# A change to a kernel

A Trainium2 kernel in raw Bass. Each change is traced through the code before it is run; then its result is given, and at the end why.

## The inputs

From the reference program:

~~~python
D_MODEL = 1024
BATCH = 1
SEQ = 512
DEPTH = 2
GRID_W = 64
CTX_LEN = 256
EPS = 1e-6
F_MIN = 1e-6
A_HEAD_DIM = 128
A_HEADS = D_MODEL // (2 * A_HEAD_DIM)
A_WIDTH = A_HEADS * A_HEAD_DIM
HGRN_CHUNK = 64
B_GROUPS = 4
B_WIDTH = D_MODEL - A_WIDTH
B_GROUP_DIM = B_WIDTH // B_GROUPS
B_CHUNK = 128
EV_IN = 5 * A_WIDTH + 2 * B_WIDTH
C_WIDTH = D_MODEL // 4
C_GROUPS = 4
C_GROUP_DIM = C_WIDTH // C_GROUPS
MLA_V_DIM = 128
MLA_HEADS = (D_MODEL - C_WIDTH) // MLA_V_DIM
MLA_NOPE = 128
MLA_ROPE = 64
MLA_QK = MLA_NOPE + MLA_ROPE
Q_LORA = 384
KV_LORA = 256
OD_IN = C_WIDTH + Q_LORA + KV_LORA + MLA_ROPE
ROPE_THETA = 10000.0
ATTN_BLOCK = 128
D_FF = 2816
CONV_W = 3
HEAD_DIM = 64
MIX_WIDTH = D_MODEL
A_HEADS_2 = MIX_WIDTH // 2 // HEAD_DIM
A_PATTERNS = ((128, 1), (512, 4), (2048, 16))
B_HEADS = MIX_WIDTH // 2 // (2 * HEAD_DIM)
C_HEADS = MIX_WIDTH // HEAD_DIM
C_KV_HEADS = C_HEADS // 4
C_HALF_WINDOW = 128
Q_BLOCK = 128
A_WIDTH_2 = A_HEADS_2 * HEAD_DIM
def setup_inputs(seed=0):
    out = dict(first_inputs(seed))
    for name, value in second_inputs(seed + 1).items():
        if name != "x":
            out[name + "_2"] = value
    return out
def setup_inputs(seed=0):
    import zlib
    import numpy as np
    out = dict(_drawn_inputs(seed))
    spreads = {}
    factors = {'ctx': 6.542,
     'norm_mix_w': 7.765,
     'norm_ffn_w': 6.514,
     'ev_onorm_w': 8.0,
     'ev_vnorm_w': 8.0,
     'ev_bs': 3.59,
     'od_qa_norm_w': 8.0,
     'od_w_qb': 2.852,
     'od_kva_norm_w': 8.0,
     'od_q_norm_w': 8.0,
     'od_k_norm_w': 8.0,
     'ffn_conv_b': 8.0,
     'ada_b_2': 4.487,
     'norm_g_2': 5.438,
     'diff_lq1_2': 8.0,
     'diff_lk1_2': 8.0,
     'diff_lq2_2': 8.0,
     'diff_lk2_2': 8.0,
     'diff_subln_g_2': 8.0,
     'c_sink_2': 5.434}
    for name, (base, spread) in spreads.items():
        noise = np.random.default_rng([zlib.crc32(name.encode()), seed]).standard_normal(out[name].shape)
        drawn = base * np.exp(spread * noise) if base else spread * noise
        out[name] = jnp.asarray(drawn.astype(out[name].dtype))
    for name, factor in factors.items():
        out[name] = (out[name] * factor).astype(out[name].dtype)
    return out
~~~

## The kernel

This version passes the check below. Parts that the changes do not touch are left out, as marked.

~~~python
from contextlib import ExitStack
import itertools
import numpy as np
import concourse.bass as bass
from concourse import mybir
F32 = mybir.dt.float32
F32R = mybir.dt.float32r
U32 = mybir.dt.uint32
ALU = mybir.AluOpType
ACT = mybir.ActivationFunctionType
AX = mybir.AxisListType
P = 128
D = 1024
KT = D // P
S = 512
CTX = 256
T = S + CTX
SEGS = [(0, S), (S, CTX)]
FF = 2816
FT = FF // P
# ... lines 21 to 39 left out
    at, out = 0, {}
# ... lines 41 to 54 left out
    up1=(2 * FT, D), down1=(FT, D), winE=(32, D), woutE=(8, D), winC=(20, D), woutC=(8, D),
)
SPLIT_BEFORE, _n = {}, 0
for _name, (_k, _) in SPLIT.items():
    SPLIT_BEFORE[_name] = _n
    _n += _k
B8 = tuple(range(8))
B5 = tuple(range(5))
V_RUNS = dict(
    win0=((6, 2, 4, 256, 12, 6),), win1=((6, 2, 4, 256, 12, 6),), wmlp=((2, 2, 4, 256, 4, 6), (4, 2, 4, 256, 7, 6)),
    winE=((8, 4, 2, 512, 8, 4), (20, 4, 2, 512, 20, 4)), winC=((10, 2, 4, 256, 10, 4),),
# ... lines 66 to 71 left out
SUMS = dict(
    adaT=(FIRST_MODS, (4, 5)), n0=(4, (0, 1, 2, 3)), win0=(19, B5), hgS0=(30, B5), hgK0=(14, (5,)), hgU0=(12, (6,)), ro0=(5, (5, 6)),
# ... lines 74 to 86 stand in the diff
    total, out = [0] * n_rings, {}
    for name, row in table.items():
# ... lines 89 to 94 left out
def bank_use(stage, k, loops=0):
# ... lines 96 to 105 left out
ADDED = ("n0", "n1", "n3", "n5", "n6")
PAIRED = (("n2", 0), ("n4", 0))
# ... lines 108 to 113 stand in the diff
BANDED_ORDER = [8 * a + r + 4 * x for a in range(2) for r in range(4) for x in range(2)]
class Step:
    def __init__(self, eng, sem):
        self.eng, self.sem, self.n = eng, sem, 0
    def mark(self, ins):
        self.n += 1
        ins.then_inc(self.sem, 1)
        return self.n
    def link(self, ins):
        self.eng.wait_ge(self.sem, self.mark(ins))
    def settle(self):
        if self.n:
            self.eng.wait_ge(self.sem, self.n)
# ... lines 127 to 133 left out
def two_blocks(nc, dram, out):
    with ExitStack() as ctx:
        def sb(name, *shape):
            return ctx.enter_context(nc.sbuf_tensor(name, [P, *shape], F32))
        def sem(name):
            return ctx.enter_context(nc.semaphore(name))
        ps = ctx.enter_context(nc.psum_tensor("ps", [P, 8, 512], F32))
        const, vecs = sb("const", CONST_N), sb("vecs", VECS_N)
        with nc.sbuf_tensor("residual_rounded", [P, KT * T], F32R) as place:
            XBR = place[:]
        XB = sb("XB", KT * T)
        mod = sb("mod", 2, 48, 2)
        mod2 = sb("mod2", 2, 24)
# ... lines 147 to 149 left out
        small = sb("small", 96)
        with nc.sbuf_tensor("squares_rounded", [P, NSQ, S], F32R) as place:
# ... lines 152 to 157 left out
        with nc.sbuf_tensor("added_rounded", [P, T], F32R) as place:
            SAR = place[:]
        SA = sb("SA", T)
        ARENA = 27292
        RING, HB = NSLOT * SLOT, KT * T
        def parts(name, at, *shape):
            with nc.sbuf_tensor(f"{name}_before", [P, at], F32), nc.sbuf_tensor(name, [P, *shape], F32R) as place:
                assert at + int(np.prod(shape)) <= RING + HB + ARENA
            return place[:]
# ... lines 167 to 175 stand in the diff
        IN_W0 = parts("in_parts_w0", ARENA_AT + WK_AT, 7, S)
        IN_R = parts("in_parts_r", ARENA_AT + WK_AT + 7 * S, 14, S)
# ... lines 178 to 203 left out
        def carve(*shapes, at=0):
            views = []
            for shape in shapes:
                n = int(np.prod(shape))
                v = arena[:, at:at + n]
                if len(shape) > 1:
                    names = [f"d{i}" for i in range(len(shape))]
                    v = v.rearrange(f"p ({' '.join(names)}) -> p {' '.join(names)}",
                                    **dict(zip(names[1:], shape[1:])))
                views.append(v)
# ... lines 214 to 219 stand in the diff
        def tiles(flat, at, k, n):
# ... lines 221 to 225 left out
        bank_full = [sem(f"bank_full{b}") for b in B8]
        bank_free = [sem(f"bank_free{b}") for b in B8]
# ... lines 228 to 234 left out
        t_ready = sem("t_ready")
        h_hi, h_even, h_odd = sem("h_hi"), sem("h_even"), sem("h_odd")
        y_out = sem("y_out")
# ... lines 238 to 243 stand in the diff
        ada_row = sem("ada_row")
        x_in = sem("x_in")
        raw_full, raw_spent, down_spent = ([sem(f"{x}{p}") for p in range(2)] for x in ("raw_full", "raw_spent", "down_spent"))
# ... lines 247 to 251 left out
        def bank_ap(stage, k):
            return ps[:, bank_use(stage, k)[0], :]
        def open_bank(eng, stage, k, loops=0):
            b, used = bank_use(stage, k, loops)
            if not (isinstance(used, int) and used == 0):
                eng.wait_ge(bank_free[b], used)
            return ps[:, b, :]
        def sums_done(ins, stage, k):
            ins.then_inc(bank_full[bank_use(stage, k)[0]], 1)
        def await_sums(eng, stage, k, loops=0):
            b, used = bank_use(stage, k, loops)
            eng.wait_ge(bank_full[b], used + 1)
            return ps[:, b, :]
        def taken(ins, stage, k):
            ins.then_inc(bank_free[bank_use(stage, k)[0]], 1)
        def await_taken(eng, stage, k, loops=0):
            b, used = bank_use(stage, k, loops)
            eng.wait_ge(bank_free[b], used + 1)
        def await_all_taken(eng, stage, n=None):
            n = SUMS[stage][0] if n is None else n
            for k in range(max(0, n - len(SUMS[stage][1])), n):
                await_taken(eng, stage, k)
        def split_use(stage, k, pairs=0):
            n = SPLIT_BEFORE[stage] + k
            return n % 2, pairs + n // 2
        def load_split(eng, stage, k, row, pairs=0):
            p, used = split_use(stage, k, pairs)
            if not (isinstance(used, int) and used == 0):
                eng.wait_ge(raw_spent[p], used)
            L = SPLIT[stage][1]
            eng.dma_start(RAW[p][:, 0:L], dram[stage][row]).then_inc(raw_full[p], 16)
# ... lines 283 to 288 left out
        def down_sum(stage, m, s):
            x, y = divmod(m, KT // 2)
            return SUMS[stage][0] // 2 * x + (KT // 2 + y // 2 if s else y)
        def down_uses(stage, x, i):
            return DOWN_BEFORE[stage] + RUN // 2 * x + i + 1
        def v_chunk(stage, k):
            unended = 0
            for x, runs in V_RUNS.items():
                for run in runs:
                    first, n = run[0:2]
                    if x == stage and first <= k < first + n:
# ... lines 300 to 309 stand in the diff
                if c == RUN - 1:
# ... lines 311 to 317 stand in the diff
                await_sums(eng, stage, LAST_SUM[stage](k))
        def split_hi(stage, k, pairs=0, spent=None):
            p, used = split_use(stage, k, pairs)
            nc.scalar.wait_ge(raw_full[p], (used + 1) * 16)
            if spent:
                await_spent(nc.scalar, *spent)
            elif before(stage, k):
                await_spent(nc.scalar, *before(stage, k))
            L = SPLIT[stage][1] if k < SPLIT[stage][0] else D
            nc.scalar.activation(WH[p][:, 0:L], RAW[p][:, 0:L], ACT.Copy).then_inc(w_hi, 1)
        def split_lo(stage, k, pairs=0):
            p, _ = split_use(stage, k, pairs)
            L = SPLIT[stage][1]
            nc.gpsimd.wait_ge(w_hi, 2 * pairs + (SPLIT_BEFORE[stage] + k + 1))
            nc.gpsimd.tensor_tensor(WL[p][:, 0:L], RAW[p][:, 0:L], WH[p][:, 0:L].bitcast(F32), ALU.subtract)\
                .then_inc(raw_spent[p], 1)
        def await_parts(eng, stage, k, pairs=0):
            p, used = split_use(stage, k, pairs)
            eng.wait_ge(raw_spent[p], used + 1)
            return WH[p], WL[p]
# ... lines 338 to 364 left out
        def add_pairs(stage, k, tiles_):
            for j in tiles_:
                nc.gpsimd.wait_ge(sq_ready, square_no(stage, k, j) + 1)
                a, b = (square_at(stage, k, x) for x in (j - 1, j))
                nc.gpsimd.tensor_tensor(b, a, b, ALU.add).then_inc(sq_pair, 1)
# ... lines 370 to 377 left out
        def spread_sum(stage, k):
            return (stage, k) if stage == "nqk" else (stage, k + batch_of(stage, k) + 1)
# ... lines 380 to 395 left out
        def square(stage, k, j):
            to = square_place(nc.scalar, stage, k, j)
            nc.scalar.activation(to, ITEMS[stage][k][0][j], ACT.Square).then_inc(sq_ready, 1)
# ... lines 399 to 414 left out
        def mean(pe, stage, k, some=None):
# ... lines 416 to 484 left out
        def scale_tile(stage, k, j, tick=None):
# ... lines 486 to 496 left out
        def scale(stage, k):
            for j in range(len(ITEMS[stage][k][0])):
                scale_tile(stage, k, j)
        def await_scaled(eng, stage, k, j):
            if j == KT - 1:
                await_taken(eng, *spread_sum(stage, k))
            else:
                eng.wait_ge(t_ready, (KT - 1) * (PARTED[stage] + k) + j + 1)
        def shift_even(stage, k):
            _, _, _, dsts, shifts, _, _ = ITEMS[stage][k]
# ... lines 507 to 515 stand in the diff
                    ins = nc.scalar.activation(dsts[j], dsts[j], ACT.Identity, bias=shifts[j])
                ins.then_inc(h_hi, 1)
        def even_low(stage, k, j):
            _, _, _, dsts, shifts, highs, lows = ITEMS[stage][k]
# ... lines 520 to 522 left out
        def odd_low(stage, k, j):
            _, _, _, dsts, _, highs, lows = ITEMS[stage][k]
            nc.gpsimd.wait_ge(h_hi, KT * (PARTED[stage] + k) + j + 1)
            nc.gpsimd.tensor_tensor(lows[j], dsts[j], highs[j].bitcast(F32), ALU.subtract).then_inc(h_odd, 1)
        def scale_parted(stage, k):
            if stage != "n0":
                invert(stage, k)
            for j in range(KT + 2):
                if j < KT:
                    scale_tile(stage, k, j)
                if j >= 2 and j % 2 == 0:
                    even_low(stage, k, j - 2)
# ... lines 535 to 540 stand in the diff
                x = X[s]
# ... lines 542 to 559 left out
        def split_features(pe, stage, c, sums, g, kt, width, src, segs, ready=None, loops=0, pairs=0):
# ... lines 561 to 609 left out
        def h_parts(norm):
            lo = LOW[LOW_AT[norm]]
            return lambda s, k: (HH[s][:, k, :], lo[s][:, k, :])
# ... lines 613 to 615 left out
        def h_there(pe, norm):
            return lambda s, k: pe.wait_ge(h_odd if k % 2 else h_even, (KT // 2) * (PARTED[norm] + s) + k // 2 + 1)
# ... lines 618 to 661 left out
        VSQ, = carve((24, P), at=4 * T)
# ... lines 663 to 668 stand in the diff
        hg_e = sem("hg_e")
# ... lines 670 to 682 left out
        STEPS = hgrn_steps()
# ... lines 684 to 729 left out
        G_BEFORE = (0, FT)
# ... lines 731 to 738 stand in the diff
            (2, S), (3, S), (2, T), (1, T), (6, S), (3, S), (6, T), (6, 6, P), (3, T), (3, 6, P), (S,), (S,))
# ... lines 740 to 763 left out
        (E_QA, E_KA, E_VA, E_QB, E_KB, E_VB, E_G, E_SP, E_T, E_BIAS) = carve(
            (4, S), (4, S), (4, 4, P), (4, S), (4, S), (4, 4, P), (8, S), (6, S), (2, 2, 4, P), (2, 2 * 896))
        (C_Q, C_K, C_V, C_G) = carve((8, S), (2, S), (4, 2, P), (8, S))
# ... lines 767 to 796 left out
        ITEMS = dict(
            n0=modulated(0, 0, (0, 1), "n0"), ro0=readout_items(0), ro1=readout_items(1), n1=modulated(0, 1, (0, 1), "n1"),
            n2=modulated(1, 0, (0, 1), "n2"), nlat=lat_items(), nqk=qk_items(), n3=modulated(1, 1, (0,), "n3"),
            n4=modulated2(0, "n4"), nB=subln_items(), n5=modulated2(1, "n5"), n6=final_items(),
        )
# ... lines 802 to 804 left out
        def means(pe, stage):
            before = ()
            for batch in batches(stage):
                for k in batch:
                    mean(pe, stage, k)
                for k in before:
                    spread(pe, stage, k)
                before = batch
            for k in before:
                spread(pe, stage, k)
# ... lines 815 to 829 left out
        def _(sp):
# ... lines 831 to 870 left out
            def tables(kind, pairs):
                for p in pairs:
                    pp = PAIRS_BEFORE[kind] + p
                    if pp >= 2:
                        k2 = kind if p >= 2 else "a" if kind == "b" else "b"
                        p2 = pp - 2 - PAIRS_BEFORE[k2]
                        await_taken(sp, k2 + "S", 8 * p2 + 7)
                    sp.dma_start(E_BIAS[:, pp % 2, 0:BIAS_PAIR[kind]], dram["bias_" + kind][p])\
                        .then_inc(e_bias[pp % 2], 16)
            for stage, (n, _) in SPLIT.items():
# ... lines 881 to 886 stand in the diff
                if n % 2:
# ... lines 888 to 900 stand in the diff
                    tables("a", range(2, 4))
# ... lines 902 to 912 left out
        def _(pe):
# ... lines 914 to 1045 left out
            def project_out(stage, hi, lo, segs, before):
                g = 0
                for c in range(KT):
                    g = split_features(pe, stage, c, stage, g, KT, P,
                                       lambda s, k: (seg_of(hi, k, s), seg_of(lo, k, s)), segs,
                                       ready=(lambda s, k: pe.wait_ge(y_lo, before + k + 1)) if c == 0 else None)
# ... lines 1052 to 1061 stand in the diff
                        wh, wl = await_parts(pe, down, k, pairs)
                        pe.wait_ge(g_lo, 2 * pairs + (G_BEFORE[l] + k + 1))
# ... lines 1064 to 1082 left out
                        if not stop:
                            ins.then_inc(down_spent[p], 1)
# ... lines 1085 to 1088 left out
                    with pe.Fori(0, RUN // 2 - 1) as i:
# ... lines 1090 to 1106 stand in the diff
                    mean(pe, "nlat", 0)
# ... lines 1108 to 1111 left out
            for c in range(9):
                split_features(pe, "qb", c, "qb", c, 3, P, lambda s, k: (QLH[:, k, :], QLL[:, k, :]), (0,),
                               ready=(lambda s, k: pe.wait_ge(lat_lo, k + 1)) if c == 0 else None)
# ... lines 1115 to 1201 left out
            for u in range(24 + 3):
# ... lines 1203 to 1207 left out
                    m_values(u - 3)
# ... lines 1209 to 1223 stand in the diff
                Q, K, VT = dict(a=(E_QA, E_KA, E_VA), b=(E_QB, E_KB, E_VB), c=(C_Q, C_K, C_V))[kind]
# ... lines 1225 to 1284 left out
            attention("a")
# ... lines 1286 to 1298 stand in the diff
            means(pe, "n6")
        @block.scalar
        def _(act):
            A = nc.scalar.activation
            act.wait_ge(const_in, 32)
            act.wait_ge(cs_ready, 1)
            A(cs[:, :, 0], V("c"), ACT.Silu).then_inc(cs_ready, 1)
# ... lines 1306 to 1454 left out
            def ffn(l, segs, after):
# ... lines 1456 to 1468 stand in the diff
                        p = split_use(down, RUN * x + c)[0]
                        A(GS[:, p, 0, :, 0:width], inner_pair(c, width, i), ACT.Copy).then_inc(g_hi, 1)
# ... lines 1471 to 1474 left out
                    if x:
                        load_table(ROOT)
                        for j in range(KT // 2):
                            await_taken(act, down, down_sum(down, j, 0))
                            square(after, 0, j)
                    with act.Fori(0, RUN // 2 - 1) as i:
                        for c in range(2, 4):
                            split_hi(down, RUN * x + c, i, (down, RUN * x + c - 2, i))
# ... lines 1483 to 1488 stand in the diff
                load_table(ROOT)
                for k in range(KT):
                    split_hi(stage, k + 2) if k + 2 < KT else after and split_hi(after, k + 2 - KT)
# ... lines 1492 to 1510 stand in the diff
            dst = [M_C[:, 0, :], M_C[:, 1, :]] + [M_QL[:, k, :] for k in range(3)]
            dst += [seg_of(M_KV, k, s) for k in range(2) for s in range(2)] + [seg_of(M_PE, 0, s) for s in range(2)]
# ... lines 1513 to 1522 stand in the diff
                if g == 1:
                    for j in range(NSQ, KT):
                        await_taken(act, "down0", down_sum("down0", j, 1))
# ... lines 1526 to 1602 left out
            await_all_taken(act, "mL")
# ... lines 1604 to 1621 stand in the diff
                    taken(A(E_G[:, g - 24, :], bank[:, :], ACT.Silu), "winE", g)
                elif dst[g]:
                    bank = await_sums(act, "winE", g)
# ... lines 1625 to 1654 left out
            await_all_taken(act, "bL")
            load_table(ROOT)
            roots("nB")
# ... lines 1658 to 1665 stand in the diff
                bank = await_sums(act, "winC", g)
                if g < 10:
                    to, scale = (C_Q[:, g, :], 0.125) if g < 8 else (C_K[:, g - 8, :], 1.0)
# ... lines 1669 to 1678 left out
        def _(pool):
# ... lines 1680 to 1737 left out
            parted = dict(up0="n1", winM="n2", up1="n3", winE="n4", winC="n5")
            for stage, (n, _) in SPLIT.items():
                if stage in ("win0", "win1", "wmlp"):
                    continue
                first = 0
                if stage in parted:
# ... lines 1744 to 1755 stand in the diff
                if stage == "kvb":
                    for c in range(2):
                        split_lo(stage, c)
                    await_all_taken(pool, "qb")
# ... lines 1760 to 1790 left out
        def _(dve):
# ... lines 1792 to 1982 left out
            def add_out(stage, segs, scalar, norm):
                for k in range(KT + 1):
# ... lines 1985 to 1990 left out
                                  stage, g)
# ... lines 1992 to 2010 stand in the diff
                            STT(FA[:, c, a + 1:a + n], bank[:, 0:n - 1], cw[:, bass.ds(i * 2 + c, 1)],
                                FA[:, c, a + 1:a + n], ALU.mult, ALU.add).then_inc(ffn_tap[c], 1)
# ... lines 2013 to 2026 stand in the diff
                        dve.wait_ge(g_hi, i * 2 + (G_BEFORE[l] + RUN * x + c + 1))
                        TT(GS[:, p, 1, :, 0:width], inner_pair(c, width, i), GS[:, p, 0, :, 0:width].bitcast(F32),
                           ALU.subtract).then_inc(g_lo, 1)
                    for c in range(2):
                        g_low(c)
                    with dve.Fori(0, RUN // 2 - 1) as i:
# ... lines 2033 to 2038 stand in the diff
                        for y in range(KT // 2):
                            m = KT // 2 * x + y
                            u = down_sum(down, m, s)
                            bank = await_sums(dve, down, u)[:, (y % per) * n:(y % per + 1) * n]
# ... lines 2043 to 2048 stand in the diff
                    TT(lo[:, k, :], y[:, k, 0:n], hi[:, k, :].bitcast(F32), ALU.subtract).then_inc(y_lo, 1)
            y_low(Y, YH0, YL0, T, 0)
            dve.wait_ge(x_in, 64)
# ... lines 2052 to 2060 stand in the diff
            for k in range(3):
# ... lines 2062 to 2122 left out
                    m_inverse((u - 5) // 4)
# ... lines 2124 to 2131 stand in the diff
                    taken(nc.vector.tensor_copy(v[:, j, :, :], bank[:, :].rearrange("p (q n) -> p q n", n=P)),
# ... lines 2133 to 2206 left out
            await_all_taken(dve, "winE")
# ... lines 2208 to 2210 left out
            await_all_taken(dve, "nB")
            TT(HL[:, 4:8, :], HL[:, 4:8, :], E_G[:, 4:8, :], ALU.mult).then_inc(y_ready, 1)
# ... lines 2213 to 2218 stand in the diff
                                            bank[:, :].rearrange("p (t q n) -> p t q n", t=2, q=2)), "winC", 10 + j)
            step.link(TS(SINKS, V("sink"), -1.0, None, ALU.mult))
            await_all_taken(dve, "winC")
# ... lines 2222 to 2275 left out
    pairs = lambda x: x.reshape(-1, 2, P, x.shape[-1]).transpose(0, 2, 1, 3).reshape(-1, P, 2 * x.shape[-1])
# ... lines 2277 to 2294 left out
        down = a["ffn_w_down"][l].reshape(FT, P, D)
# ... lines 2296 to 2314 left out
        for first, n, per, width, _, _ in runs:
# ... lines 2316 to 2356 left out
~~~

## The check

Each version is built for the chip and then run in the instruction-level simulator with its race detector on. The run must end, and the outputs must be finite and agree with the reference within bounds. A version can fail by a data race, a semaphore race, a deadlock, NaN or inf, wrong values, a read of memory that it has not written, or a refusal by the build. The simulator fills memory that was never written with NaN and refuses most reads of bytes that still belong to an earlier tile. The race detector takes semaphore waits and drains, with what follows from them, as order. Queue order serves between TensorE's matmuls and transposes, except in the row-tile case below; on another engine it does not order a compute instruction's write after an earlier compute instruction's read, whatever the distance. It also counts as data races, when nothing orders them, two engines on one PSUM bank and 32-partition quadrant, reads included; two matmuls from different row tiles of one tiling mode into one bank and quadrant; and two Pool instructions in which different Q7 cores both read or both write the same 16 partitions, the cores being counted from each operand's start partition. A wait on an engine's compute instruction covers its earlier compute instructions. Most reads of SBUF or PSUM bytes last written under another tensor's name are refused, padding included.

## Change 1, to the kernel above

~~~diff
--- before.py
+++ after.py
@@ -74,13 +74,13 @@
     win1=(19, B5), hgS1=(30, B5), hgK1=(14, (5,)), hgU1=(12, (6,)), ro1=(5, (5, 6)),
     wmlp=(14, B5), sv=(8, B8), wout0=(16, B8),
     n1=(4, B8), up0=(88, B8), down0=(12, B8),
-    n2=(4, (5, 6, 7)), winM=(11, B5), nlat=(6, (5, 6, 7)), qb=(9, B8), ropek=(1, (7,)), kvb=(24, B5), nqkM=(2, (5,)), nqk=(21, (6, 7)),
+    n2=(4, (5, 6)), n2d=(2, (7, 4)), winM=(11, B5), nlat=(6, (5, 6, 7)), qb=(9, B8), ropek=(1, (7,)), kvb=(24, B5), nqkM=(2, (5,)), nqk=(21, (6, 7)),
     fa=(4, (0, 1, 2, 3)), ropeq=(3, (0, 1, 2)), fb=(2, (3, 4)),
     mS=(24, (0, 2)), mT=(24, (4,)), mV=(6, (6,)), mL=(6, (7,)), woutM=(8, B8),
-    n3=(2, B8), up1=(44, (0, 1, 2, 3)), down1=(8, B8),
-    n4=(2, B8), winE=(32, B8), aS=(32, (0, 1, 2, 3)), aT=(32, (4, 5)), aV=(4, (6,)), aL=(4, (7,)),
+    n3=(2, (6, 7)), n3d=(2, (4, 5)), up1=(44, (0, 1, 2, 3)), down1=(8, B8),
+    n4=(2, (2, 3)), n4d=(2, (4, 5)), winE=(32, B8), aS=(32, (0, 1, 2, 3)), aT=(32, (4, 5)), aV=(4, (6,)), aL=(4, (7,)),
     bS=(32, (0, 1, 2, 3)), bT=(16, (4, 5)), bV=(4, (6,)), bL=(4, (7,)), nB=(5, B8), woutE=(8, B8),
-    n5=(2, B8), winC=(20, B8), cS=(64, (0, 1, 2, 3)), cT=(64, (4, 5)), cV=(8, (6,)), cL=(8, (7,)), woutC=(8, B8),
+    n5=(2, (6, 7)), n5d=(2, (4, 5)), winC=(20, B8), cS=(64, (0, 1, 2, 3)), cT=(64, (4, 5)), cV=(8, (6,)), cL=(8, (7,)), woutC=(8, B8),
     n6=(2, B8),
 )
 def uses(table, n_rings, ring):
@@ -108,6 +108,9 @@
 BATCHED = dict(ro0=(range(4),), ro1=(range(4),), nlat=(range(5),), nqk=(range(9), range(9, 21)), nB=(range(4),))
 RS_COLS = 48
 PARTED = dict(n0=0, n1=2, n2=4, n3=6, n4=7, n5=8)
+DEFERRED = dict(n2="winM", n3="up1", n4="winE", n5="winC")
+U_HALF = S // 2 + 2
+U_SIZE = KT * 2 * U_HALF
 PAIRS = dict(a=4, b=4, c=8)
 PAIRS_BEFORE = dict(a=0, b=4, c=8)
 UNITS_BEFORE = dict(a=0, b=16, c=32)
@@ -167,9 +170,12 @@
         H_AT, ARENA_AT = RING, RING + HB
         WHR, WLR = parts("w_high", 2 * D, 2, D), parts("w_low", 4 * D, 2, D)
         HH = (parts("h_high", H_AT, KT, S), parts("h_ctx_high", H_AT + KT * S, KT, CTX))
-        LOW_AT = dict(n1=24 * T, n2=15 * T, n3=24 * T, n4=32 * S, n5=32 * S)
+        LOW_AT = dict(n1=24 * T, n2=15 * T, n3=24 * T, n4=32 * S + 64, n5=32 * S + 64)
         LOW = {at: (parts(f"h_low{at}", ARENA_AT + at, KT, S), parts(f"h_ctx_low{at}", ARENA_AT + at + KT * S, KT, CTX))
                for at in sorted(set(LOW_AT.values()))}
+        U_AT = dict(n2=(24 * T, 24 * T + U_SIZE), n3=(16 * S, 16 * S + U_SIZE), n4=(24 * S, 32 * S + 64 + KT * S),
+                    n5=(16 * S, 16 * S + U_SIZE))
+        UNS = {x: [parts(f"unscaled{x}{j}", ARENA_AT + at, KT, 2, U_HALF) for j, at in enumerate(ats)] for x, ats in U_AT.items()}
         YH0, YL0 = (parts(f"y{x}_both", ARENA_AT + x * KT * T, KT, T) for x in (1, 2))
         YH, YLo = (parts(f"y{x}", ARENA_AT + x * KT * S, KT, S) for x in (0, 1))
         WK_AT = 18 * T
@@ -214,6 +220,7 @@
                 at += n
             assert at <= ARENA, at
             return views
+        ROW = SA[:, 0:S]
         XL = XB[:, 0:KT * S].rearrange("p (k n) -> p k n", k=KT)
         XC = XB[:, KT * S:].rearrange("p (k n) -> p k n", k=KT)
         X, H = (XL, XC), (HL, HC)
@@ -238,6 +245,7 @@
         h_ready = sem("h_ready")
         lb_step = sem("lb_step")
         out_done = sem("out_done")
+        u_hi, u_lo, u_row = sem("u_hi"), sem("u_lo"), sem("u_row")
         ada_early = [sem(f"ada_early{u}") for u in range(2 * FIRST_MODS)]
         ada_full = [sem(f"ada_full{c}") for c in range(ADA_SLOTS)]
         ada_half, ada_sums = sem("ada_half"), sem("ada_sums")
@@ -300,10 +308,10 @@
                         return run, k - first, k == first + n - 1, unended + k - first
                     unended += n - 1
             return None
-        def await_spent(eng, stage, k, pairs=0):
+        def await_spent(eng, stage, k, pairs=None):
             if stage[:2] == "up":
                 ns = SUMS[stage][0] // (2 * FT)
-                eng_loops = (FT // 2 - 1) if isinstance(pairs, int) and pairs == 0 else pairs
+                eng_loops = FT // 2 - 1 if pairs is None else pairs
                 await_sums(eng, stage, ns * (k % 4) + ns - 1, eng_loops)
             elif stage[:4] == "down":
                 x, c = divmod(k, RUN)
@@ -311,7 +319,7 @@
                     await_sums(eng, stage, SUMS[stage][0] // 2 * (x + 1) - 1)
                 else:
                     p = split_use(stage, k)[0]
-                    eng.wait_ge(down_spent[p], down_uses(stage, x, pairs + c // 2))
+                    eng.wait_ge(down_spent[p], down_uses(stage, x, (0 if pairs is None else pairs) + c // 2))
             elif v_chunk(stage, k) and not v_chunk(stage, k)[2]:
                 eng.wait_ge(v_spent, v_chunk(stage, k)[3] + 1)
             else:
@@ -507,9 +515,11 @@
             for j in range(0, KT, 2):
                 nc.scalar.wait_ge(h_even, KT // 2 * (PARTED[stage] + k) + j // 2 + 1)
                 nc.scalar.activation(dsts[j], dsts[j], ACT.Identity, bias=shifts[j]).then_inc(h_ready, 1)
-        def shift_high(stage, k):
+        def shift_high(stage, k, between=None):
             _, _, _, dsts, shifts, highs, _ = ITEMS[stage][k]
             for j in range(KT):
+                if between and j == 4:
+                    between()
                 await_scaled(nc.scalar, stage, k, j)
                 ins = nc.scalar.activation(highs[j], dsts[j], ACT.Identity, bias=shifts[j])
                 if j % 2:
@@ -535,6 +545,74 @@
         def odd_lows(stage, k):
             for j in range(1, KT, 2):
                 odd_low(stage, k, j)
+        def u_base(norm):
+            return (KT + 1) * list(DEFERRED).index(norm)
+        def u_shifts(norm):
+            at = dict(n2=mod[:, 1, 0:KT, 0:1], n3=mod[:, 1, 24:24 + KT, 0:1], n4=mod2[:, 0, 0:KT].unsqueeze(2),
+                      n5=mod2[:, 1, 0:KT].unsqueeze(2))
+            return at[norm].to_broadcast([P, KT, 2])
+        def halves(x):
+            return x.rearrange("p (b n) -> p b n", b=2)
+        def u_high(norm, tiles_):
+            srcs, _, gains = ITEMS[norm][0][0:3]
+            for k in tiles_:
+                if k == 0:
+                    nc.scalar.activation(UNS[norm][0][:, :, 0, S // 2:U_HALF], u_shifts(norm), ACT.Copy).then_inc(u_hi, 1)
+                nc.scalar.activation(UNS[norm][0][:, k, :, 0:S // 2], halves(srcs[k]), ACT.Identity, scale=gains[k])\
+                    .then_inc(u_hi, 1)
+        def u_low(norm, tiles_):
+            srcs, _, gains = ITEMS[norm][0][0:3]
+            for k in tiles_:
+                if k == 0:
+                    nc.vector.wait_ge(u_hi, u_base(norm) + 1)
+                    nc.vector.tensor_tensor(UNS[norm][1][:, :, 0, S // 2:U_HALF], u_shifts(norm),
+                                            UNS[norm][0][:, :, 0, S // 2:U_HALF].bitcast(F32), ALU.subtract).then_inc(u_lo, 1)
+                nc.vector.wait_ge(u_hi, u_base(norm) + k + 2)
+                nc.vector.scalar_tensor_tensor(UNS[norm][1][:, k, :, 0:S // 2], halves(srcs[k]), gains[k],
+                                               UNS[norm][0][:, k, :, 0:S // 2].bitcast(F32), ALU.mult, ALU.subtract)\
+                    .then_inc(u_lo, 1)
+        def row_copy(norm):
+            bank = await_sums(nc.scalar, *spread_sum(norm, 0))
+            nc.scalar.activation(ROW, bank[:, :], ACT.Copy).then_inc(u_row, 1)
+        def unscaled_sums(pe, norm, x, between):
+            stage, (uh, ul) = DEFERRED[norm], UNS[norm]
+            wh, wl = await_parts(pe, stage, x)
+            banks = open_bank(pe, norm + "d", x), open_bank(pe, stage, x)
+            for k in range(KT):
+                if x == 0:
+                    pe.wait_ge(u_lo, u_base(norm) + k + 2)
+                cols = slice(k * P, (k + 1) * P)
+                for j, (w, u) in enumerate(((wh, uh), (wh, ul), (wl, uh))):
+                    begin, end = k == 0 and j == 0, k == KT - 1 and j == 2
+                    second = nc.tensor.matmul(banks[0][:, 0:S // 2], w[:, cols], u[:, k, 1, 0:S // 2], start=begin, stop=end)
+                    first = nc.tensor.matmul(banks[1][:, 0:U_HALF], w[:, cols], u[:, k, 0, :], start=begin, stop=end)
+                if k == KT - 1:
+                    sums_done(second, norm + "d", x)
+                    sums_done(first, stage, x)
+                for at, what in between:
+                    if at == k:
+                        what()
+        def unscaled_two(pe, norm):
+            if (norm, 0) in PAIRED:
+                unscaled_sums(pe, norm, 0, [(KT - 1, lambda: mean(pe, norm, 0, range(KT // 2 + 1, KT, 2)))])
+                unscaled_sums(pe, norm, 1, [(4, lambda: spread(pe, norm, 0))])
+            else:
+                unscaled_sums(pe, norm, 0, [(5, lambda: mean(pe, norm, 0))])
+                unscaled_sums(pe, norm, 1, [(1, lambda: spread(pe, norm, 0))])
+        def shift_col(x):
+            return small[:, 88 + x:89 + x]
+        def times_row(step, norm, x, to):
+            stage = DEFERRED[norm]
+            a, b = await_sums(nc.vector, stage, x), await_sums(nc.vector, norm + "d", x)
+            nc.vector.wait_ge(u_row, list(DEFERRED).index(norm) + 1)
+            step.mark(nc.vector.tensor_copy(shift_col(x), a[:, S // 2:S // 2 + 1]))
+            step.mark(nc.vector.tensor_tensor(to[:, 0:S // 2], a[:, 0:S // 2], ROW[:, 0:S // 2], ALU.mult))
+            taken(nc.vector.tensor_tensor(to[:, S // 2:S], b[:, 0:S // 2], ROW[:, S // 2:S], ALU.mult), norm + "d", x)
+            step.settle()
+            await_taken(nc.vector, norm + "d", x)
+        def scaled_sums(step, norm, x, to, scale_):
+            times_row(step, norm, x, to)
+            taken(nc.vector.tensor_scalar(to, to, shift_col(x), scale_, ALU.add, ALU.mult), DEFERRED[norm], x)
         def modulated(l, which, segs, parts_of):
             items = []
             for s in segs:
@@ -663,6 +741,7 @@
         VB4 = VB.rearrange("p (t q) n -> p t q n", q=4)
         ssq, rsq = small[:, 8:32], small[:, 32:56]
         G, FA = carve((FT, T), (2, T))
+        GATE, = carve((S,), at=24 * T + KT * S)
         hg_q = sem("hg_q")
         hg_g = sem("hg_g")
         hg_b = sem("hg_b")
@@ -731,8 +810,9 @@
         DOWN_BEFORE = dict(down0=0, down1=RUN - 1)
         def inner_pair(c, width, i=0):
             flat = G.rearrange("p k n -> p (k n)")
-            two = flat[:, bass.ds(i * (4 * T) + c * 2 * T, 2 * T)] if not isinstance(i, int) else flat[:, c * 2 * T:(c + 1) * 2 * T]
-            return two.rearrange("p (k n) -> p k n", k=2)[:, :, 0:width]
+            n = 2 * width
+            two = flat[:, bass.ds(i * (2 * n) + c * n, n)] if not isinstance(i, int) else flat[:, c * n:(c + 1) * n]
+            return two.rearrange("p (k n) -> p k n", k=2)
         ffn_tap = [sem("ffn_tap0"), sem("ffn_tap1")]
         ffn_silu = [sem("ffn_silu0"), sem("ffn_silu1")]
         (M_C, M_QL, M_KV, M_PE, M_QN, M_QP, M_KN, M_V, M_P, M_T, M_COS, M_SIN) = carve(
@@ -881,6 +961,13 @@
                 if stage in ("win0", "win1", "wmlp"):
                     continue
                 first = 2 if stage in ("woutE", "woutC") else 0
+                if stage == "winE":
+                    with sp.Fori(0, 4) as i:
+                        for k in range(2):
+                            load_split(sp, stage, k, i * 2 + k, i)
+                    await_sums(sp, "winE", 1)
+                    tables("a", range(2))
+                    first = 8
                 with sp.Fori(first // 2, n // 2) as i:
                     for k in range(2):
                         load_split(sp, stage, k, i * 2 + k, i)
@@ -888,13 +975,11 @@
                     load_split(sp, stage, n - 1, n - 1)
                 if stage == "winM":
                     await_all_taken(sp, "down0")
+                    await_sums(sp, "winM", 1)
                     for name, to in (("cos", M_COS), ("sin", M_SIN)):
                         sp.dma_start(to, dram[name]).then_inc(m_tab, 16)
                     for name, to in (("cc", M_CC), ("dft", M_DFT)):
                         sp.dma_start(to, dram[name]).then_inc(m_dft, 16)
-                if stage == "down1":
-                    await_all_taken(sp, "up1")
-                    tables("a", range(2))
                 if stage == "winE":
                     for k in range(2):
                         load_split(sp, "woutE", k, k)
@@ -1052,10 +1137,15 @@
             def ffn(l, segs, norm, after):
                 up, down = f"up{l}", f"down{l}"
                 ns = len(segs)
-                with pe.Fori(0, FT // 2) as i:
+                if norm in DEFERRED:
+                    unscaled_two(pe, norm)
+                    for c in range(2, 4):
+                        split_features(pe, up, c, up, ns * c, KT, P, h_parts(norm), segs,
+                                       ready=h_there(pe, norm) if c == 2 else None)
+                with pe.Fori(norm in DEFERRED, FT // 2) as i:
                     for c in range(4):
                         split_features(pe, up, c, up, ns * c, KT, P, h_parts(norm), segs, loops=i, pairs=2 * i,
-                                       ready=h_there(pe, norm) if c == 0 else None)
+                                       ready=h_there(pe, norm) if c == 0 and norm not in DEFERRED else None)
                 for x in range(2):
                     def hidden(c, pairs, start, stop):
                         k = RUN * x + c
@@ -1090,17 +1180,15 @@
                         for c in range(2, 4):
                             hidden(c, i, False, False)
                     hidden(RUN - 1, 0, False, True)
-                mean(pe, after, 0, range(KT // 2 + 1, KT, 2))
             project_out("wout0", YH0, YL0, (0, 1), 0)
             means(pe, "n1")
             ffn(0, (0, 1), "n1", "n2")
-            spread(pe, "n2", 0)
-            g = 0
-            for c in range(8):
+            unscaled_two(pe, "n2")
+            mean(pe, "n2", 1)
+            g = 2
+            for c in range(2, 8):
                 g = split_features(pe, "winM", c, "winM", g, KT, P, h_parts("n2"), (0,) if c < 5 else (0, 1),
-                                   ready=h_there(pe, "n2") if c in (0, 5) else None)
-                if c == 1:
-                    mean(pe, "n2", 1)
+                                   ready=h_there(pe, "n2") if c in (2, 5) else None)
                 if c == 2:
                     spread(pe, "n2", 1)
                 if c == 5:
@@ -1209,15 +1297,14 @@
                 if u >= 6 and u % 4 == 2:
                     m_norms((u - 6) // 4)
             project_out("woutM", YH, YLo, (0,), 8)
-            means(pe, "n3")
             ffn(1, (0,), "n3", "n4")
-            spread(pe, "n4", 0)
-            for c in range(32):
+            unscaled_two(pe, "n4")
+            for c in range(2, 32):
                 if c // 4 in (2, 5):
                     split_values(pe, "winE", c, h_tok_parts("n4"))
                 else:
                     split_features(pe, "winE", c, "winE", c, KT, P, h_parts("n4"), (0,),
-                                   ready=h_there(pe, "n4") if c == 0 else None)
+                                   ready=h_there(pe, "n4") if c == 2 else None)
             await_all_taken(pe, "winE")
             def attention(kind):
                 n = 4 * PAIRS[kind]
@@ -1286,13 +1373,13 @@
             attention("b")
             means(pe, "nB")
             project_out("woutE", YH, YLo, (0,), 16)
-            means(pe, "n5")
-            for c in range(20):
+            unscaled_two(pe, "n5")
+            for c in range(2, 20):
                 if c in (10, 11):
                     split_values(pe, "winC", c, h_tok_parts("n5"))
                 else:
                     split_features(pe, "winC", c, "winC", c, KT, P, h_parts("n5"), (0,),
-                                   ready=h_there(pe, "n5") if c == 0 else None)
+                                   ready=h_there(pe, "n5") if c == 2 else None)
             await_all_taken(pe, "winC")
             attention("c")
             project_out("woutC", YH, YLo, (0,), 24)
@@ -1456,13 +1543,20 @@
                 up, down = f"up{l}", f"down{l}"
                 ns = len(segs)
                 width = sum(SEGS[s][1] for s in segs)
-                with act.Fori(0, FT // 2) as i:
+                def gate_pair(c, i, ahead_=True):
+                    if ahead_:
+                        split_hi(up, 2 * c + 2, 2 * i, (up, 2 * c, i))
+                    for x in range(ns):
+                        await_taken(act, up, 2 * ns * c + x, i)
+                    A(FA[:, c, 0:width], FA[:, c, 0:width], ACT.Silu).then_inc(ffn_silu[c], 1)
+                    if ahead_:
+                        split_hi(up, 2 * c + 3, 2 * i, (up, 2 * c + 1, i))
+                if l:
+                    gate_pair(0, 0, False)
+                    gate_pair(1, 0)
+                with act.Fori(l, FT // 2) as i:
                     for c in range(2):
-                        split_hi(up, 2 * c + 2, 2 * i, (up, 2 * c, i))
-                        for x in range(ns):
-                            await_taken(act, up, 2 * ns * c + x, i)
-                        A(FA[:, c, 0:width], FA[:, c, 0:width], ACT.Silu).then_inc(ffn_silu[c], 1)
-                        split_hi(up, 2 * c + 3, 2 * i, (up, 2 * c + 1, i))
+                        gate_pair(c, i)
                 await_all_taken(act, up)
                 for x in range(2):
                     def g_high(c, i=0):
@@ -1483,6 +1577,7 @@
                             g_high(c, i)
                     split_hi(down, RUN * x + RUN - 1)
                     g_high(RUN - 1)
+                u_high(after, range(KT // 2))
             act.wait_ge(y_ready, 1)
             y_high(Y, YH0, T)
             def out_squares(stage, norm, after, segs):
@@ -1492,19 +1587,31 @@
                     for s in range(segs):
                         await_taken(act, stage, segs * k + s)
                         square(norm, s, k)
+                    if norm in DEFERRED:
+                        u_high(norm, (k,))
                 for s in range(segs):
                     root(norm, s)
+            def down_squares(norm):
+                stage, down = DEFERRED[norm], dict(n2="down0", n4="down1")[norm]
+                split_hi(stage, 0)
+                for j in range(KT // 2, KT):
+                    if j == KT - 1:
+                        split_hi(stage, 1)
+                    await_taken(act, down, down_sum(down, j, 0))
+                    square(norm, 0, j)
+                    u_high(norm, (j,))
+                root(norm, 0)
+            def deferred_shift(norm):
+                stage = DEFERRED[norm]
+                split_hi(stage, 2, 0, (stage, 0, 0))
+                row_copy(norm)
+                shift_high(norm, 0, lambda: split_hi(stage, 3, 0, (stage, 1, 0)))
             out_squares("wout0", "n1", "up0", 2)
             for s in range(2):
                 shift_high("n1", s)
             ffn(0, (0, 1), "n2")
-            split_hi("winM", 0)
-            split_hi("winM", 1)
-            for j in range(KT // 2, KT):
-                await_taken(act, "down0", down_sum("down0", j, 0))
-                square("n2", 0, j)
-            root("n2", 0)
-            shift_high("n2", 0)
+            down_squares("n2")
+            deferred_shift("n2")
             for j in range(NSQ):
                 await_taken(act, "down0", down_sum("down0", j, 1))
                 square("n2", 1, j)
@@ -1513,10 +1620,11 @@
             LAT_SQUARES = {2: [(0, 0)], 3: [(0, 1)], 4: [(0, 2)], 7: [(1, 0), (1, 1)], 8: [(2, 0), (2, 1)], 9: [(3, 0)], 10: [(4, 0)]}
             first_sum = {0: 0, 1: 1, 2: 2, 3: 3, 4: 4, 5: 5, 7: 6, 9: 7}
             for g, to in enumerate(dst):
-                if g in first_sum:
+                if first_sum.get(g, 0) >= 2:
                     ahead("winM", first_sum[g])
-                bank = await_sums(act, "winM", g)
-                taken(A(to, bank[:, 0:to.shape[-1]], ACT.Copy), "winM", g)
+                if g >= 2:
+                    bank = await_sums(act, "winM", g)
+                    taken(A(to, bank[:, 0:to.shape[-1]], ACT.Copy), "winM", g)
                 for k, j in LAT_SQUARES.get(g, ()):
                     await_taken(act, "winM", g)
                     square("nlat", k, j)
@@ -1604,18 +1712,13 @@
             await_all_taken(act, "fb")
             y_high(YM, YH, S)
             out_squares("woutM", "n3", "up1", 1)
-            shift_high("n3", 0)
+            deferred_shift("n3")
             ffn(1, (0,), "n4")
-            split_hi("winE", 0)
-            split_hi("winE", 1)
-            for j in range(KT // 2, KT):
-                await_taken(act, "down1", down_sum("down1", j, 0))
-                square("n4", 0, j)
-            root("n4", 0)
-            shift_high("n4", 0)
+            down_squares("n4")
+            deferred_shift("n4")
             dst = [(E_QA[:, k, :], 0.125) for k in range(4)] + [(E_KA[:, k, :], 1.0) for k in range(4)] + [None] * 4
             dst += [(E_QB[:, k, :], 0.125) for k in range(4)] + [(E_KB[:, k, :], 1.0) for k in range(4)] + [None] * 4
-            for g in range(32):
+            for g in range(2, 32):
                 ahead("winE", g)
                 if g >= 24:
                     bank = await_sums(act, "winE", g)
@@ -1658,8 +1761,8 @@
             act.wait_ge(y_ready, 2)
             y_high(HL, YH, S)
             out_squares("woutE", "n5", "winC", 1)
-            shift_high("n5", 0)
-            for g in range(20):
+            deferred_shift("n5")
+            for g in range(2, 20):
                 ahead("winC", g)
                 if g in (10, 11):
                     continue
@@ -1744,12 +1847,19 @@
                     first = 1
                     for k in range(2):
                         split_lo(stage, k)
-                    if (parted[stage], 0) in PAIRED:
-                        add_pairs(parted[stage], 0, range(KT // 2 + 1, KT, 2))
-                    odd_lows(parted[stage], 0)
+                        if (parted[stage], 0) in PAIRED:
+                            add_pairs(parted[stage], 0, (KT // 2 + 1 + 2 * k,))
+                    if parted[stage] in DEFERRED:
+                        first = 2
+                        for k in range(2):
+                            split_lo(stage, 2 + k)
+                            for j in range(4 * k + 1, 4 * k + 4, 2):
+                                odd_low(parted[stage], 0, j)
+                    else:
+                        odd_lows(parted[stage], 0)
                     if stage == "winM":
                         first = 3
-                        for k in range(2, 6):
+                        for k in range(4, 6):
                             split_lo(stage, k)
                     if len(ITEMS[parted[stage]]) == 2:
                         odd_lows(parted[stage], 1)
@@ -1992,19 +2102,26 @@
                     for s in segs:
                         if k >= 2:
                             add_square(norm, s, k - 1)
-            def ffn(l, segs):
+                    if norm in DEFERRED and k:
+                        u_low(norm, (k - 1,))
+            def ffn(l, segs, after):
                 up, down = f"up{l}", f"down{l}"
                 ns = len(segs)
+                inner, width = G.rearrange("p k n -> p (k n)"), sum(SEGS[s][1] for s in segs)
                 cw = V(f"cw{l}")
                 taps = l * (FT // 2) * 4
                 rounds = l * (FT // 2)
                 gate2 = lambda k, s: mod[:, l, 40 + k, s:s + 1]
-                with dve.Fori(0, FT // 2) as i:
-                    for c in range(2):
+                def gate_pair(c, i, unscaled=False):
                         g = 2 * ns * c
                         for x, s in enumerate(segs):
                             a, n = SEGS[s]
-                            bank = await_sums(dve, up, g + x, i)
+                            if unscaled:
+                                times_row(step, "n3", 0, GATE)
+                                step.link(TS(GATE, GATE, shift_col(0), None, ALU.add))
+                                bank = GATE
+                            else:
+                                bank = await_sums(dve, up, g + x, i)
                             TS(FA[:, c, a:a + n], bank[:, 0:n], cw[:, bass.ds(i * 2 + (FT + c), 1)],
                                V(f"cb{l}")[:, bass.ds(i * 2 + c, 1)], ALU.mult, ALU.add).then_inc(ffn_tap[c], 1)
                             dve.wait_ge(ffn_tap[c], i * (2 * ns) + (taps + 2 * x + 1))
@@ -2013,14 +2130,23 @@
                             dve.wait_ge(ffn_tap[c], i * (2 * ns) + (taps + 2 * x + 2))
                             taken(STT(FA[:, c, a:a + n - 1], bank[:, 1:n], cw[:, bass.ds(i * 2 + (2 * FT + c), 1)],
                                       FA[:, c, a:a + n - 1], ALU.mult, ALU.add), up, g + x)
+                        if unscaled:
+                            times_row(step, "n3", 1, GATE)
+                            dve.wait_ge(ffn_silu[c], i + (rounds + 1))
+                            taken(STT(inner[:, 0:S], GATE, shift_col(1), FA[:, c, 0:S], ALU.add, ALU.mult), up, 1)
+                            return
                         dve.wait_ge(ffn_silu[c], i + (rounds + 1))
                         for x, s in enumerate(segs):
                             a, n = SEGS[s]
                             bank = await_sums(dve, up, g + ns + x, i)
-                            taken(TT(G.rearrange("p k n -> p (k n)")[:, bass.ds(i * (2 * T) + (c * T + a), n)],
+                            taken(TT(inner[:, bass.ds(i * (2 * width) + (c * width + a), n)],
                                      bank[:, 0:n], FA[:, c, a:a + n], ALU.mult), up, g + ns + x)
-                flat = G.rearrange("p k n -> p (k n)")
-                width = sum(SEGS[s][1] for s in segs)
+                if l:
+                    gate_pair(0, 0, True)
+                    gate_pair(1, 0)
+                with dve.Fori(l, FT // 2) as i:
+                    for c in range(2):
+                        gate_pair(c, i)
                 for x in range(2):
                     def g_low(c, i=0):
                         p = split_use(down, RUN * x + c)[0]
@@ -2033,6 +2159,8 @@
                         for c in range(2, 4):
                             g_low(c, i)
                     g_low(RUN - 1)
+                    if x:
+                        u_low(after, range(KT // 2))
                     for s in segs:
                         n = SEGS[s][1]
                         per = S // n
@@ -2043,6 +2171,10 @@
                             ins = STT(X[s][:, m, :], bank, gate2(m, s), X[s][:, m, :], ALU.mult, ALU.add)
                             if y % per == per - 1:
                                 taken(ins, down, u)
+                            if x and s == 0 and y:
+                                u_low(after, (m - 1,))
+                        if x and s == 0:
+                            u_low(after, (KT - 1,))
             def y_low(y, hi, lo, n, before):
                 for k in range(KT):
                     dve.wait_ge(y_hi, before + k + 1)
@@ -2052,9 +2184,11 @@
             add_out("wout0", (0, 1), lambda k, s: mod[:, 0, 16 + k, s:s + 1], "n1")
             for s in range(2):
                 scale_parted("n1", s)
-            ffn(0, (0, 1))
-            for s in range(2):
-                scale_parted("n2", s)
+            ffn(0, (0, 1), "n2")
+            scale_parted("n2", 0)
+            for c in range(2):
+                scaled_sums(step, "n2", c, M_C[:, c, :], 1.0)
+            scale_parted("n2", 1)
             invert("nlat", 0)
             for k in range(3):
                 scale_tile("nlat", 0, k, lat_scaled if k < 2 else None)
@@ -2124,8 +2258,10 @@
             y_low(YM, YH, YLo, S, 8)
             add_out("woutM", (0,), lambda k, s: mod[:, 1, 16 + k, s:s + 1], "n3")
             scale_parted("n3", 0)
-            ffn(1, (0,))
+            ffn(1, (0,), "n4")
             scale_parted("n4", 0)
+            for c in range(2):
+                scaled_sums(step, "n4", c, E_QA[:, c, :], 0.125)
             for v, g0 in ((E_VA, 8), (E_VB, 20)):
                 for j in range(4):
                     bank = await_sums(dve, "winE", g0 + j)
@@ -2213,6 +2349,8 @@
             y_low(HL, YH, YLo, S, 16)
             add_out("woutE", (0,), lambda k, s: mod2[:, 0, 16 + k:17 + k], "n5")
             scale_parted("n5", 0)
+            for c in range(2):
+                scaled_sums(step, "n5", c, C_Q[:, c, :], 0.125)
             for j in range(2):
                 bank = await_sums(dve, "winC", 10 + j)
                 taken(nc.vector.tensor_copy(C_V[:, 2 * j:2 * j + 2, :, :],
~~~

### Trace

1. Hunks in order.
- SUMS: n2 moves to banks (5,6). New n2d (7,4), n3d (4,5), n4d (4,5), n5d (4,5). n3 and n5 move to (6,7), n4 to (2,3).
- DEFERRED, U_HALF = 258, U_SIZE = 4128. LOW_AT of n4/n5 grows by 64. New UNS buffers in the arena.
- ROW = SA[:, 0:S]. Semaphores u_hi, u_lo, u_row.
- await_spent takes pairs=None. shift_high gains a callback.
- New u_high, u_low, row_copy, unscaled_sums, times_row, scaled_sums.
- GATE carve; inner_pair uses a stride of width.
- sp: winE loads split 8/24, bias tables moved, and M_COS loads wait for winM sum 1.
- pe: the first two chunks of winM, up1, winE and winC use UNS; the up1 loop starts at 1.
- act: gate_pair, down_squares, deferred_shift.
- pool: split_lo reordered with odd_low.
- dve: u_low calls, first gate pair peeled, scaled_sums.

2. Arena space, with ARENA = 27292 and T = 768. n2: UNS at 18432..22560 and 22560..26688; G and FA end at 16896 + 1536 = 18432; LOW n2 is 11520..17664. n3: UNS 8192..12320 and 12320..16448, with FA at 16896, LOW n3 at 18432..22528 and GATE at 22528..23040. n4: UNS 12288..16416 and 20544..24672, with LOW n4's first part at 16448..20544. For l = 1 G now uses 22*512 = 11264, below 12288. Everything is disjoint and inside the arena.

3. Do the later DMAs overwrite live UNS bytes? M_COS starts at 23296, inside UNS n2[1]. The new `await_sums(sp, "winM", 1)` precedes it, and PE completes in program order. E_BIAS is 21504..25088 and overlaps UNS n4[1]; `await_sums(sp, "winE", 1)` precedes `tables("a", range(2))`. G for l = 1 reaches 8192 only at chunk 16, after DVE has waited for sums 0 and 1, the only readers of UNS n3. Closed.

4. Can sp's wait for winE sum 1 block its own supply? Rows 0..7 are issued first, and sums 0 and 1 need only rows 0 and 1. It cannot.

5. Bank order. n2d sum 1 uses bank 4, and winM's sum 4 also uses bank 4; n2d precedes winM in SUMS and is taken by DVE in times_row. n4 uses banks 2 and 3, reopened by winE 2 and 3 after the taken increments. The up1 ring 0..3 is disjoint from 4..7.

6. Counts of u_hi/u_lo: each norm gives 1 (shift columns) + 8 = 9, and u_base is 9 * index. For k = 0 u_low waits for base+1 then base+2; for k = 7, base+9. PE waits for u_lo base+2 to base+9. The shift write is ordered before tile 0 by the count. These match.

7. Does the down loop hang? u_low for tile 3 needs u_high tile 3, issued after the last g_high, with no dependence on DVE's x = 1 evacuation. For tiles 4..7, act awaits down_sum(j) taken, squares, then runs u_high. DVE runs u_low(m-1) only after taking sum m, so act's input always precedes. Tile 7 needs split_hi(stage, 1), which needs down's last weights spent, and PE provides that without u_lo. No cycle is seen.

8. Operands. F32R moving widths are 256 and 258, both within one bank. times_row reads one PSUM tensor per DVE instruction plus ROW in SBUF. shift_col comes from PSUM column 256, which is the w·shift product, and the read is settled before use. ROW is written by act under the name SA and read under SA. The matmuls reading its F32R alias finish before the spread sum is full.

9. row_copy brings act to the spread bank:
`bank = await_sums(nc.scalar, *spread_sum(norm, 0))`
`nc.scalar.activation(ROW, bank[:, :], ACT.Copy).then_inc(u_row, 1)`
Who else reads this bank? await_scaled gives `if j == KT - 1: await_taken(eng, *spread_sum(stage, k))`, so the last scale_tile frees the spread bank, and tiles 0..6 post t_ready. The scaler runs on DVE: `scale_parted("n2", 0)` stands in the dve block, and Pool cannot read PSUM. The body of scale_tile is left out, but its last instruction hands the spread bank back, so DVE reads it. Are the two reads ordered?

10. For n2, spread_sum is sum 1, bank 6. Act order in deferred_shift: split_hi(winM, 2) waits for raw_full and for winM sum 0; row_copy waits for bank_full[6]; shift_high waits for t_ready only afterwards. Nothing before row_copy waits for DVE's scaling of this norm. On DVE, scale_parted runs invert and scale_tile 0..7. u_row did not exist in the unchanged scale_tile, and its only wait is `nc.vector.wait_ge(u_row, ...)` in times_row, after scale_parted. So act's copy of 512 columns and DVE's first scaling reads (tiles 0..2) both start on the spread matmul's completion, with no edge between them.

11. Could one wait close this from behind? For tile 0, no act signal after the copy is required. The Trainium skill's PSUM page says ScalarE and VectorE reading one bank and quadrant together raise a collision and mostly return wrong data, even reading against reading. The check counts that as a data race. The spread covers all 128 partitions, so the quadrants coincide.

12. The same pattern repeats for n3 (bank 7), n4 (bank 3) and n5 (bank 7). First met is n2, after down0.

13. Remaining changes: inner_pair offset i*2n + c*n matches the write offset i*(2*width) + c*width. At l = 1, i = 10, it ends at 22*512. The peeled gate_pair(0) posts taken for up 0 and 1 and returns, and ffn_silu's count i + rounds + 1 stays consistent.

14. Forecast: arena, counts and deadlock checks close. The unordered act and DVE reads of the n2 spread bank remain, present on every schedule as a missing edge. A PSUM bank conflict reported as a data race is expected first. The residual doubt is the left-out body of scale_tile.

Verdict before the run: it fails with a data race (chance of passing: 13 in 100).

### Result

The version failed with a data race.

~~~text
PsumBankConflict: PSUM bank conflict (core 0): Activation READ(ps) and the earlier DVE READ(ps) both use PSUM bank 6, partitions 0-31, and nothing orders them: the earlier instruction is DVE instruction #771 and engine Activation is only synchronized with DVE instructions through #768.
Prior Instruction I-16117 : DVE TensorScalarPtr out=[dt.float32@arena_set+12544:[[27292, 128], [1, 512]]] in=[dt.float32@XB_set+1024:[[6144, 128], [1, 512]], dt.float32@gain_set+36:[[64, 128], [1, 1]], dt.float32@ps_set+3072:[[4096, 128], [1, 512]]] op0=AluOpType.mult reverse0=False op1=AluOpType.mult reverse1=False apply_transpose=False is_tensor_scalar_addr=False is_scalar_tensor_tensor=True is_tensor_tensor_scan=False negate_second_output=False  update:S[t_ready]++1
Current Instruction I-12410 : ACT Activation wait:S[bank_full6]>=44 out=[dt.float32@SA_set:[[768, 128], [1, 512]]] in=[dt.float32@ps_set+3072:[[4096, 128], [1, 512]], 0, 1, 0] func=ActivationFunctionType.Copy  update:S[u_row]++1
~~~

## Trying a fix

Steps 9 and 10 found it: DVE #771 scales from bank 6 while `row_copy` reads it after `bank_full6`>=44, synchronized only through #768. `scale_parted` must await `u_row`, for all four norms. Likewise unordered: `times_row(step, "n3", 1, GATE)` overwrites GATE after the last tap's read.

~~~diff
--- before.py
+++ after.py
@@ -538,4 +538,6 @@
             if stage != "n0":
                 invert(stage, k)
+            if stage in DEFERRED and k == 0:
+                nc.vector.wait_ge(u_row, list(DEFERRED).index(stage) + 1)
             for j in range(KT + 2):
                 if j < KT:
@@ -2132,6 +2134,6 @@
                                       FA[:, c, a:a + n - 1], ALU.mult, ALU.add), up, g + x)
                         if unscaled:
+                            dve.wait_ge(ffn_silu[c], i + (rounds + 1))
                             times_row(step, "n3", 1, GATE)
-                            dve.wait_ge(ffn_silu[c], i + (rounds + 1))
                             taken(STT(inner[:, 0:S], GATE, shift_col(1), FA[:, c, 0:S], ALU.add, ALU.mult), up, 1)
                             return
~~~

The copy now precedes DVE's scaling, whose last tile frees the bank, so PE's reuse is ordered too. The wait follows `invert`, which the spread likely needs; `row_copy` otherwise needs only sum 0, whose `u_low` work is already issued, so no cycle appears. The SiLU follows the tap's `taken`, closing the GATE write. No count or space changes. Left-out bodies and further hidden races in a large change remain the risk. Chance of passing: 66 in 100.

The patched version passed the check.

The pass confirms that the added order is enough: the bank 6 conflict is gone and no other fault appears in the simulator; the patched version was not run on a chip. The patch cures the fault and gives up the overlap of the copy with the first tiles' scaling. The GATE hunk is not proven, since no run tested it alone, and it gives up the products' overlap with the SiLU. The forecast's "otherwise needs only sum 0" is false: `split_hi` also waits for `raw_full`. That the spread needs `invert` is a guess at left-out lines.

## Why change 1 failed

The deciding rule is in the check: two engines on one bank and quadrant need an order, reads included. Before the change ScalarE had no such read: it took scaled tiles through `await_scaled`. The Trainium skill's PSUM page measured ScalarE-read with VectorE-read colliding and returning mostly wrong data, so on a chip wrong values are to be expected where the reads overlap.

The trace in hindsight. Steps 9 to 11 decided it, with the right pair, bank and norm. Step 2 is false: "Everything is disjoint". LOW n2 at 11520..17664 overlaps G and FA (0..18432), and UNS n4[1] at 20544..24672 overlaps LOW n3 (18432..22528); such regions are separated in time, not in space. Step 3 is false in one detail, where it calls sums 0 and 1 "the only readers of UNS n3": `u_low` on DVE reads its high part too. PE waits for `u_lo` before those sums, so DVE's wait for them still covers that read. Step 9 inferred the body of `scale_tile` from left-out lines; the message confirms it. Step 8's claim about the matmuls on the F32R alias also rests on left-out lines. Missed by the trace, and shown by no run: before the patch `times_row(step, "n3", 1, GATE)` rewrote GATE with no printed wait on the last tap's read of it on the same engine. The failing run showed the conflict for n2 alone; the patched version passed with all four norms ordered, so the n3, n4 and n5 repeats in step 12 were never seen to fail.

To carry over. When a change adds a read or a write of a PSUM bank on one engine, list the other engines' reads and writes in that bank and the same 32-partition quadrants, and find what orders each against it; a shared "bank full" wait orders neither reader against the other.
